# A change to a kernel

A Trainium2 kernel in raw Bass. Each change is traced through the code before it is run; then its result is given, and at the end why.

## The inputs

From the reference program:

~~~python
D_MODEL = 1024
BATCH = 1
SEQ = 2048
DEPTH = 1
DN_HEADS = 4
DN_HEAD_DIM = 128
DN_WIDTH = DN_HEADS * DN_HEAD_DIM
DN_CONV = 5
DN_CHUNK = 64
N_DIR = 2
SWA_Q_HEADS = 8
SWA_KV_HEADS = 2
SWA_HEAD_DIM = 64
SWA_WIDTH = SWA_Q_HEADS * SWA_HEAD_DIM
SWA_KV_WIDTH = SWA_KV_HEADS * SWA_HEAD_DIM
WINDOW = 128
BLOCK = 128
ROPE_THETA = 10000.0
EPS = 1e-6
MIX_WIDTH = DN_WIDTH + SWA_WIDTH
SPLITS = (DN_WIDTH, DN_WIDTH, DN_WIDTH, DN_WIDTH, N_DIR * DN_HEADS, N_DIR * DN_HEADS,
          SWA_WIDTH, SWA_KV_WIDTH, SWA_KV_WIDTH, SWA_WIDTH)
IN_WIDTH = 4 * DN_WIDTH + 2 * N_DIR * DN_HEADS + 2 * SWA_WIDTH + 2 * SWA_KV_WIDTH
CHUNK = 64
N_LEFT_CHUNKS = 8
BAND = (N_LEFT_CHUNKS + 1) * CHUNK
ATT_HEADS = 8
ATT_HEAD_DIM = 64
D_ATT = ATT_HEADS * ATT_HEAD_DIM
D_CONV = D_MODEL // 2
CONV_WIDTH = 3
MAX_REL = 128
N_REL = 2 * MAX_REL + 1
NEG_BIG = -1e30
IN_SIZES = (D_ATT, D_ATT, D_ATT, D_ATT, D_CONV, D_CONV, D_CONV, D_CONV, D_MODEL, D_MODEL)
IN_COLS = sum(IN_SIZES)
def setup_inputs(seed=0):
    out = dict(first_inputs(seed))
    for name, value in second_inputs(seed + 1).items():
        if name != "x":
            out[name + "_2"] = value
    return out
def setup_inputs(seed=0):
    import zlib
    import numpy as np
    out = dict(_drawn_inputs(seed))
    spreads = {}
    factors = {'norm_w': 3.812,
     'dn_out_norm_w': 19.309,
     'swa_q_norm_w': 8.0,
     'swa_k_norm_w': 8.0,
     'swa_sinks': 8.0,
     'rel_bias_2': 64.0,
     'conv_b_2': 64.0,
     'norm_g_2': 8.0,
     'w_att_out_2': 5.694}
    for name, (base, spread) in spreads.items():
        noise = np.random.default_rng([zlib.crc32(name.encode()), seed]).standard_normal(out[name].shape)
        drawn = base * np.exp(spread * noise) if base else spread * noise
        out[name] = __import__('jax').numpy.asarray(drawn.astype(out[name].dtype))
    for name, factor in factors.items():
        out[name] = (out[name] * factor).astype(out[name].dtype)
    return out
~~~

## The kernel

This version passes the check below. Parts that the changes do not touch are left out, as marked.

~~~python
from contextlib import ExitStack
import numpy as np
import concourse.bass as bass
from concourse import mybir
F32 = mybir.dt.float32
F32R = mybir.dt.float32r
I32 = mybir.dt.int32
ALU = mybir.AluOpType
ACT = mybir.ActivationFunctionType
AX_X = mybir.AxisListType.X
P = 128
SEQ = 2048
TILES = SEQ // P
DM = 1024
KT = DM // P
EPS = 1e-6
NCOL = 512
GROUPS = SEQ // NCOL
DN_HEADS = 4
DN_W = DN_HEADS * P
DN_TAPS = 5
DN_TILES = 3 * DN_W // P
GATES = 8
ROW_COLS = 784
ROW_GROUP = ROW_COLS // 2
BETA_AT = 0
SWQ_AT = 16
SWV_AT = SWQ_AT + 640
SW_HEADS = 8
HD = 64
C_ID, C_TRIF, C_TRIB, C_ONES, C_MINF, C_MINB, C_MAXF, C_MAXB = range(8)
# ... lines 32 to 37 stand in the diff
        self.nc, self.name, self.stack, self.used = nc, name, ExitStack(), []
    def __enter__(self):
        self.stack.__enter__()
        return self
    def __exit__(self, *e):
        r = self.stack.__exit__(*e)
        if e[0] is None:
            self.nc.clear_and_free_semaphores(self.used)
            self.nc.all_engine_barrier()
        return r
    def sb(self, name, shape, dt=F32):
        return self.stack.enter_context(self.nc.sbuf_tensor(f"{self.name}_{name}", shape, dt))
    def ps(self, name, shape):
        return self.stack.enter_context(self.nc.psum_tensor(f"{self.name}_{name}", shape, F32))
    def sem(self, name):
        self.used.append(self.nc.alloc_semaphore(f"{self.name}_{name}"))
        engines = (self.nc.gpsimd, self.nc.scalar, self.nc.vector, self.nc.tensor, self.nc.sync)
        engines[len(self.used) % len(engines)].sem_inc(self.used[-1], START)
        return self.used[-1]
    def sems(self, name, n):
        return [self.sem(f"{name}{i}") for i in range(n)]
def split_products(nc, out, parts, first=True, last=True):
    n = len(parts)
    for i, (ah, al, bh, bl) in enumerate(parts):
        nc.tensor.matmul(out, ah, bh, start=(first and i == 0), stop=False)
        nc.tensor.matmul(out, ah, bl, start=False, stop=False)
        mm = nc.tensor.matmul(out, al, bh, start=False, stop=(last and i == n - 1))
    return mm
def of_pair(j, t):
    return 2 * j + t, t % 2, j + t // 2
def tile_pairs(eng, step, peel=1):
    H = TILES // 2
    with eng.Fori(0, H - peel) as j:
        for t in range(2):
            step(j, t, 2 * peel + 1 - t)
    for j in range(H - peel, H):
        for t in range(2):
            step(j, t, TILES - 1 - (2 * j + t))
def norm_transpose(nc, name, x, norm_row, consts, hi, lo):
    with Ctx(nc, name) as c:
        S = range(4)
# ... lines 79 to 96 left out
        N = TILES // 4
        def pairs(eng, step, first=lambda: None):
# ... lines 99 to 107 left out
        def _(sp):
            for s in S:
                sp.dma_start(xb[s][:], x[s]).then_inc(x_in[s], 16)
                if s == 1:
                    sp.dma_start(wrow[:], norm_row.to_broadcast([P, DM])).then_inc(w_in, 16)
# ... lines 113 to 119 left out
        def _(act):
            def roots(j, p):
                q = p % 2
                for e, (s, u, at) in enumerate(slots(j, p)):
                    act.wait_ge(x_in[s], 16 * u + 16 + START)
                    act.wait_ge(turned[s], u + START)
                    nc.scalar.activation(xs[s][:], xb[s][:], ACT.Square,
                                         accum_out=stat[q][:, 0, e:e + 1]).then_inc(sumsq[q], 1)
# ... lines 128 to 138 left out
        def _(dve):
            def norms(j, p):
# ... lines 141 to 143 left out
                nc.vector.tensor_scalar(stat[q][:, 1, :], stat[q][:, 0, :], 1.0 / DM, EPS, ALU.mult,
                                        ALU.add).then_inc(var_ready[q], 1)
# ... lines 146 to 162 left out
        def _(pe):
            pe.wait_ge(const_in, 16 + START)
            with pe.Fori(0, N) as j:
                for s in S:
                    pe.wait_ge(xs_ready[s], j + 1 + START)
                    pe.wait_ge(lo_ready[s], j + START)
                    for k in range(KT):
                        at = slice(k * P, (k + 1) * P)
# ... lines 171 to 177 left out
def feature_tile(nc, out, whi, wlo, hi, lo):
    for g in range(GROUPS):
        at = slice(g * NCOL, (g + 1) * NCOL)
        mm = split_products(nc, out[:, at], [(whi[:, k, :], wlo[:, k, :], hi[:, k, at], lo[:, k, at])
                                             for k in range(KT)])
    return mm
def project_conv(nc, w_tiles, conv_w, hi, lo, out):
    PAD = DN_TAPS // 2
    with Ctx(nc, "pc") as c:
# ... lines 187 to 201 left out
        N = DN_TILES // 2
# ... lines 203 to 239 left out
        def _(dve):
# ... lines 241 to 244 left out
            def step(j, more):
                for s in range(2):
# ... lines 247 to 250 left out
                    for t in range(1, DN_TAPS):
                        dve.wait_ge(tap_done[s], j * DN_TAPS + t + START)
                        nc.vector.scalar_tensor_tensor(
                            out=acc[s][:], in0=pre[s][:, t:t + SEQ], scalar=taps[s][:, t:t + 1],
                            in1=acc[s][:], op0=ALU.mult, op1=ALU.add).then_inc(tap_done[s], 1)
# ... lines 256 to 273 left out
def project_rows(nc, name, w_groups, n_groups, width, hi, lo, out, func=ACT.Copy):
    with Ctx(nc, name) as c:
# ... lines 276 to 278 left out
        ob = [c.sb(f"ob{s}", [P, width]) for s in range(2)]
# ... lines 280 to 288 left out
        pieces = [slice(a * KT // 4, (a + 1) * KT // 4) for a in range(4)]
        @block.sync
        def _(sp):
            def store(g, t):
                sp.wait_ge(copied[t % 2], g * H + t // 2 + 1 + START)
                sp.dma_start(out[t, :, bass.ds(g * width, width)], ob[t % 2][:]).then_inc(stored[t % 2], 16)
# ... lines 295 to 310 left out
        def _(act):
            with act.Fori(0, n_groups) as g:
# ... lines 313 to 317 left out
                for t in range(TILES):
# ... lines 319 to 321 left out
                    nc.scalar.activation(ob[s][:], pp[s][:, 0:width], func).then_inc(copied[s], 1)
# ... lines 323 to 330 left out
        def _(pe):
            with pe.Fori(0, n_groups) as g:
                for t in range(TILES):
                    s = t % 2
                    at = slice(t * P, (t + 1) * P)
# ... lines 336 to 343 left out
def delta_prepare(nc, consts, qkv, pack):
    W = DN_W
    with Ctx(nc, "dp") as c:
# ... lines 347 to 461 left out
        def _(dve):
            def front(j, t, front_waits=True):
# ... lines 464 to 467 left out
                nc.vector.reduce_sum(norm[:, 3, :], sq[:].rearrange("p (m t) -> p m t", m=8), AX_X).then_inc(
                    summed, 1)
                dve.wait_ge(summed, i + 1 + START)
                nc.vector.tensor_scalar(norm[:, 0, :], norm[:, 3, :], EPS, None, ALU.add).then_inc(eps_added, 1)
# ... lines 472 to 481 left out
                for part, frm in ((0, 4), (1, 0)):
                    ins = nc.vector.tensor_tensor(
                        out[s][:, part, :].rearrange("p (h t) -> p h t", h=4),
                        qk[s][:, frm * P:(frm + 4) * P].rearrange("p (h t) -> p h t", h=4),
                        norm[:, 2, frm:frm + 4].unsqueeze(2).to_broadcast([P, 4, P]), ALU.mult)
                ins.then_inc(normed[s], 1)
# ... lines 488 to 493 left out
def delta_gates(nc, consts, rows, dt_bias, a_log, gates):
    N = TILES * GATES
    with Ctx(nc, "dg") as c:
        logits = c.sb("logits", [P, TILES, 2 * GATES])
        tri = c.sb("tri", [P, 3, P])
        bias = c.sb("bias", [P, GATES])
# ... lines 500 to 502 left out
        neg = c.sb("neg", [P, TILES, GATES])
# ... lines 504 to 521 left out
        def _(sp):
# ... lines 523 to 527 left out
            sp.dma_start(bias[:], dt_bias.to_broadcast([P, GATES])).then_inc(loaded, 16)
            sp.dma_start(alog[:], a_log.to_broadcast([P, GATES])).then_inc(loaded, 16)
# ... lines 530 to 536 left out
        def _(act):
            act.wait_ge(loaded, 80 + START)
            nc.scalar.activation(beta[:], logits[:, :, 0:GATES], ACT.Sigmoid).then_inc(act_step, 1)
            nc.scalar.activation(rate[:], alog[:], ACT.Exp).then_inc(act_step, 1)
            act.wait_ge(dve_step, 3 + START)
            nc.scalar.activation(e[:], low[:], ACT.Exp).then_inc(act_step, 1)
# ... lines 543 to 546 left out
            nc.scalar.activation(ecum[:], cum[:], ACT.Exp).then_inc(act_step, 1)
            for d in range(2):
                nc.scalar.activation(pk[:, d, :, G_EREST, :], rest[:, :, 4 * d:4 * d + 4], ACT.Exp)
                act_ins = nc.scalar.activation(
                    pk[:, d, :, G_ETOT, :],
                    sums[:, 1, 0:N].rearrange("p (t g) -> p t g", g=GATES)[:, :, 4 * d:4 * d + 4], ACT.Exp)
# ... lines 553 to 556 left out
        def _(dve):
            bc = [P, TILES, GATES]
            dve.wait_ge(loaded, 80 + START)
            nc.vector.tensor_tensor(x[:], logits[:, :, GATES:2 * GATES], bias[:].unsqueeze(1).to_broadcast(bc),
                                    ALU.add).then_inc(dve_step, 1)
            dve.wait_ge(dve_step, 1 + START)
            nc.vector.tensor_scalar(neg[:], x[:], -1.0, None, ALU.mult).then_inc(dve_step, 1)
            dve.wait_ge(dve_step, 2 + START)
            nc.vector.tensor_tensor(low[:], x[:], neg[:], ALU.min).then_inc(dve_step, 1)
            dve.wait_ge(act_step, 3 + START)
            nc.vector.tensor_scalar(e[:], e[:], 1.0, None, ALU.add).then_inc(dve_step, 1)
            dve.wait_ge(act_step, 4 + START)
            nc.vector.scalar_tensor_tensor(out=soft[:], in0=x[:], scalar=0.0, in1=ln[:], op0=ALU.max,
                                           op1=ALU.add).then_inc(dve_step, 1)
            dve.wait_ge(dve_step, 5 + START)
            nc.vector.tensor_tensor(g[:], soft[:], rate[:].unsqueeze(1).to_broadcast(bc), ALU.mult).then_inc(
# ... lines 573 to 581 left out
            for d in range(2):
                at = slice(4 * d, 4 * d + 4)
# ... lines 584 to 591 left out
        def _(pe):
            pe.wait_ge(dve_step, 7 + START)
            cums = sums[:, 0, 0:N].rearrange("p (t g) -> p t g", g=GATES)
            for d in range(2):
                at = slice(4 * d, 4 * d + 4)
# ... lines 597 to 599 left out
def delta_scan(nc, consts, level_masks, pack, gates, o):
    W = DN_W
    NL = len(LEVELS) - 1
    last = TILES - 1
    with Ctx(nc, "ds") as c:
# ... lines 605 to 609 left out
        D = range(2)
# ... lines 611 to 626 left out
        ob = [c.sb(f"ob{d}", [P, W]) for d in D]
# ... lines 628 to 656 left out
        waited = c.sem("waited")
# ... lines 658 to 665 left out
        def _(sp):
# ... lines 667 to 670 left out
            def step(i, more):
# ... lines 672 to 677 left out
                for d in D:
                    sp.wait_ge(o_copied[d], i + 1 + START)
                    sp.dma_start(o[d, tile_of(d, i)], ob[d][:]).then_inc(stored[d], 16)
# ... lines 681 to 695 left out
        def _(pool):
            def gate(i, d, dst, part, kind):
                nc.gpsimd.tensor_tensor(dst[:], heads(pk[d][:, part, :]),
                                        gt[d][:, kind, :].unsqueeze(2).to_broadcast([P, 4, P]),
# ... lines 700 to 705 left out
            def chunk(i, more):
# ... lines 707 to 713 left out
                for d in D:
                    pool.wait_ge(gated[d], 4 * i + 4 + START)
                    pool.wait_ge(state_done[d], i + START)
                    pool.sem_inc(pool_waited, 1)
# ... lines 718 to 727 left out
        def _(dve):
            dve.wait_ge(const_in, 80 + START)
            id4 = ident[:].unsqueeze(1).to_broadcast([P, 4, P])
# ... lines 731 to 736 left out
            def row_operand(i, d):
                dve.wait_ge(pack_in[d], 32 * i + 32 + START)
                dve.wait_ge(row_done[d], i + START)
                nc.vector.tensor_tensor(tri_g[d][:], tri[:, d, :].unsqueeze(1).to_broadcast([P, 4, P]),
                                        gt[d][:, G_G, :].unsqueeze(2).to_broadcast([P, 4, P]),
                                        ALU.mult).then_inc(row_rhs[d], 1)
            def differences(i, d):
                dve.wait_ge(row_done[d], i + 1 + START)
                dve.wait_ge(a_t_done[d], i + START)
                for h in range(4):
                    at = slice(h * P, (h + 1) * P)
# ... lines 748 to 750 left out
                    ins = nc.vector.scalar_tensor_tensor(out=dec[d][:, 1, h, :], in0=ps[d][:, 3, at],
                                                         scalar=gt[d][:, G_CUM, h:h + 1], in1=valid[:, d, :],
                                                         op0=ALU.subtract, op1=ALU.min)
                ins.then_inc(diff_done[d], 1)
            def first_level(i, d):
                dve.wait_ge(decay_done[d], 2 * i + 2 + START)
                for h in range(4):
                    ins = nc.vector.scalar_tensor_tensor(out=neg_m[d][:, h, :], in0=pk[d][:, 3, h * P:(h + 1) * P],
                                                         scalar=gt[d][:, G_NBETA, h:h + 1],
                                                         in1=dec[d][:, 0, h, :], op0=ALU.mult, op1=ALU.mult)
                ins.then_inc(m_done[d], 1)
                dve.wait_ge(m_done[d], i + 1 + START)
                dve.sem_inc(waited, 1)
                nc.vector.copy_predicated(t1[d][:], masks[:, (1 - d) * len(LEVELS), :].unsqueeze(1).to_broadcast(
                    [P, 4, P]), neg_m[d][:]).then_inc(t1_done[d], 1)
            def chunk(i, more):
                for n in range(NL):
                    for d in D:
                        dve.wait_ge(y_done[d], i * NL + n + 1 + START)
                        dve.sem_inc(waited, 1)
                        nc.vector.copy_predicated(
                            z[d][:, n], masks[:, d * len(LEVELS) + n + 1, :].unsqueeze(1).to_broadcast([P, 4, P]),
# ... lines 773 to 782 left out
                for d in D:
# ... lines 784 to 787 left out
                    for h in range(4):
                        ins = nc.vector.scalar_tensor_tensor(out=state[d][:, h, :], in0=state[d][:, h, :],
                                                             scalar=etot[d][:, h:h + 1],
                                                             in1=ps[d][:, 1, h * P:(h + 1) * P],
                                                             op0=ALU.mult, op1=ALU.add)
                    ins.then_inc(state_done[d], 1)
# ... lines 794 to 803 left out
        def _(act):
            def decays(i, d):
                act.wait_ge(diff_done[d], i + 1 + START)
                nc.scalar.activation(dec[d][:, 0], dec[d][:, 0], ACT.Exp, scale=-1.0).then_inc(decay_done[d], 1)
                nc.scalar.activation(dec[d][:, 1], dec[d][:, 1], ACT.Exp).then_inc(decay_done[d], 1)
            def chunk(i, more):
# ... lines 810 to 827 left out
                for d in D:
                    act.wait_ge(o_done[d], i + 1 + START)
                    act.wait_ge(stored[d], 16 * i + START)
                    nc.scalar.copy(ob[d][:], ps[d][:, 3, :]).then_inc(o_copied[d], 1)
# ... lines 832 to 837 left out
        def _(pe):
            pe.wait_ge(const_in, 80 + START)
            pe.wait_ge(preset, 2 * (2 + NL) + START)
            cols = [slice(h * P, (h + 1) * P) for h in range(4)]
# ... lines 842 to 912 left out
def rope_rows(nc, consts, rows, norm_row, cos, sin, out):
    NH = 10
    W = NH * HD
    with Ctx(nc, "rr") as c:
        ident = c.sb("ident", [P, P])
        wrow = c.sb("wrow", [P, NH, HD])
        S = range(2)
        x = [c.sb(f"x{s}", [P, NH, HD]) for s in S]
        cs = [c.sb(f"cs{s}", [P, 2, HD]) for s in S]
        sq = [c.sb(f"sq{s}", [P, NH, HD]) for s in S]
        st = [c.sb(f"st{s}", [P, 4, NH]) for s in S]
        xn = [c.sb(f"xn{s}", [P, NH, HD]) for s in S]
        xw = [c.sb(f"xw{s}", [P, NH, HD]) for s in S]
        xc = [c.sb(f"xc{s}", [P, NH, HD]) for s in S]
        xr = [c.sb(f"xr{s}", [P, NH, HD]) for s in S]
# ... lines 928 to 944 left out
        def _(sp):
# ... lines 946 to 954 left out
            sp.dma_start(wrow[:], norm_row.to_broadcast([P, W]).rearrange("p (h d) -> p h d", h=NH)).then_inc(
# ... lines 956 to 963 left out
        def _(pool):
# ... lines 965 to 969 left out
            def step(j, t, follow):
# ... lines 971 to 976 left out
                for a, b in ((0, 32), (32, 0)):
                    nc.gpsimd.tensor_tensor(xr[s][:, :, a:a + 32], xw[s][:, :, b:b + 32],
                                            cs[s][:, 1, a:a + 32].unsqueeze(1).to_broadcast([P, NH, 32]),
# ... lines 980 to 983 left out
        def _(dve):
            def sums(j, t):
                i, s, u = of_pair(j, t)
                dve.wait_ge(m["squared"][s], u + 1 + START)
                nc.vector.reduce_sum(st[s][:, 0, :], sq[s][:], AX_X).then_inc(m["summed"][s], 1)
                dve.wait_ge(m["summed"][s], u + 1 + START)
                nc.vector.tensor_scalar(st[s][:, 1, :], st[s][:, 0, :], 1.0 / HD, EPS, ALU.mult,
                                        ALU.add).then_inc(m["eps_added"][s], 1)
            def norm(j, t):
# ... lines 993 to 996 left out
                nc.vector.tensor_tensor(xn[s][:], x[s][:], st[s][:, 3, :].unsqueeze(2).to_broadcast([P, NH, HD]),
# ... lines 998 to 1003 left out
                nc.vector.tensor_tensor(xc[s][:], xw[s][:], cs[s][:, 0, :].unsqueeze(1).to_broadcast([P, NH, HD]),
                                        ALU.mult).then_inc(m["cosed"][s], 1)
            def rotate(j, t):
# ... lines 1007 to 1010 left out
                nc.vector.tensor_tensor(y[s][:, 0:4, :].rearrange("p a (g d) -> p g a d", g=2),
                                        xc[s][:, 0:8, :].rearrange("p (g a) d -> p g a d", g=2),
                                        xr[s][:, 0:8, :].rearrange("p (g a) d -> p g a d", g=2), ALU.add)
                nc.vector.tensor_tensor(y[s][:, 4, :].rearrange("p (g d) -> p g d", g=2), xc[s][:, 8:10, :],
                                        xr[s][:, 8:10, :], ALU.add).then_inc(m["rotated"][s], 1)
# ... lines 1016 to 1026 left out
                i, s, u = of_pair(j, t)
                act.wait_ge(m["eps_added"][s], u + 1 + START)
                nc.scalar.activation(st[s][:, 2, :], st[s][:, 1, :], ACT.Sqrt).then_inc(m["rooted"][s], 1)
            def step(j, t, follow):
                i, s, u = of_pair(j, t)
                if follow > 0:
                    root(j, t + 1)
                act.wait_ge(m["turned"][s], u + 1 + START)
                act.wait_ge(m["stored"][s], 16 * u + START)
                nc.scalar.copy(yt[s][:].rearrange("p a t -> p (a t)"), pt[s][:, 0:5 * P]).then_inc(m["copied"][s], 1)
                act.wait_ge(m["copied"][s], u + 1 + START)
                act.dma_start(out[i], yt[s][:]).then_inc(m["stored"][s], 16)
            root(0, 0)
            tile_pairs(act, step)
        @block.tensor
        def _(pe):
            pe.wait_ge(const_in, 32 + START)
            with pe.Fori(0, H) as j:
                for s in S:
                    pe.wait_ge(m["rotated"][s], j + 1 + START)
                    pe.wait_ge(m["copied"][s], j + START)
                    for a in range(5):
                        mm = nc.tensor.transpose(pt[s][:, a * P:(a + 1) * P], y[s][:, a, :], ident[:])
                    mm.then_inc(m["turned"][s], 1)
def attention(nc, name, consts, load_tile, n_kt, bias_of, bias_shape, load_bias, sink_rows, head_at, shapes, span, out,
              ahead_load=None):
    nq, nk_tiles, vw = shapes
    first, end, ahead = span
    scale = float(HD) ** -0.5
    S = range(2)
    with Ctx(nc, name) as c:
        ident = c.sb("ident", [P, P])
        bias = c.sb("bias", bias_shape)
        sink = c.sb("sink", [P, 2, 8])
        qr = c.sb("qr", [P, nq, SEQ])
        kr = c.sb("kr", [P, nk_tiles, SEQ])
        vr = c.sb("vr", [P, TILES, vw])
# ... lines 1064 to 1070 stand in the diff
        den = [c.sb(f"den{s}", [P, 4, 8]) for s in S]
        ob = [c.sb(f"ob{s}", [P, 8, HD]) for s in S]
        bank = 512 if n_kt * P <= 512 else 1024
        s_ps = [c.ps(f"s{s}", [P, bank]) for s in S]
        t_ps = c.ps("t", [P, 1024])
        o_ps = [c.ps(f"o{half}", [P, 4, P]) for half in S]
# ... lines 1077 to 1090 stand in the diff
        weighed = c.sem("weighed")
        sink_diff = c.sems("sink_diff", 2)
        sink_exp = c.sems("sink_exp", 2)
        den_sum = c.sems("den_sum", 2)
        den_inv = c.sems("den_inv", 2)
        normed = c.sems("normed", 2)
        half_done = c.sems("half_done", 2)
        stored = c.sems("stored", 2)
        block = c.stack.enter_context(nc.Block())
        sinks = sink_rows is not None
        n_const = 2 + 2 * sinks
        LD = load_tile.n_dma
        def wait(eng, sem, count):
            if not (isinstance(count, int) and count <= 0):
                eng.wait_ge(sem, count + START)
        def fixed(t):
            lo = max(0, t + ahead + 1 - n_kt)
            n = min(TILES, t + ahead + 1) - lo
            return t, t // 2, t % 2, lo, n, (n_kt - (t + ahead + 1 - lo)) * P
        def in_loop(j, t):
            return 2 * j + t, j + t // 2, t % 2, 2 * j + (t + ahead + 1 - n_kt), n_kt, 0
        def program(eng, tile, flush=None):
            for t in range(first):
                tile(fixed(t - 1) if t else None, fixed(t), fixed(t + 1))
            with eng.Fori(0, (end - first) // 2) as j:
                for t in (first, first + 1):
                    tile(in_loop(j, t - 1), in_loop(j, t), in_loop(j, t + 1))
            for t in range(end, TILES):
                tile(fixed(t - 1), fixed(t), fixed(t + 1) if t + 1 < TILES else None)
            if flush:
                flush(fixed(TILES - 1))
        def lagged(before, now, h, lag):
            return (now, h - lag) if h >= lag else (before, h - lag + 8)
        @block.sync
        def _(sp):
            load_tile(sp, 0, qr, kr, vr, tile_in)
            sp.dma_start(ident[:], consts[:, C_ID * P:(C_ID + 1) * P]).then_inc(const_in, 16)
            load_bias(sp, bias).then_inc(const_in, 16)
            if sinks:
                for a in range(2):
                    sp.dma_start(sink[:, a, :], sink_rows.to_broadcast([P, 8])).then_inc(const_in, 16)
            with sp.Fori(1, TILES) as t:
                sp.wait_ge(tile_in, t * (LD * 16) + START)
                load_tile(sp, t, qr, kr, vr, tile_in)
            if ahead_load:
                sp.dma_start(ahead_load[0], ahead_load[1]).then_inc(ahead_in, 16)
                sp.wait_ge(ahead_in, 16 + START)
            for s in S:
                sp.wait_ge(stored[s], 16 * TILES // 2 + START)
        def tile_loaded(eng, t):
            if isinstance(t, int):
                eng.wait_ge(tile_in, LD * 16 * min(TILES, t + ahead + 1) + START)
            else:
                eng.wait_ge(tile_in, t * (LD * 16) + LD * 16 * (ahead + 1) + START)
        @block.gpsimd
        def _(pool):
            def tile(before, now, after):
                t, u, s, lo, n, b0 = now
                tile_loaded(pool, t)
                wait(pool, weighed, 8 * (t - 1))
                pool.sem_inc(pool_waited, 1)
                nc.gpsimd.tensor_copy(q[s][:], qr[:, :, bass.ds(t * P, P)]).then_inc(qv_staged[s], 1)
                nc.gpsimd.tensor_copy(v[s][:, 0:n, :], vr[:, bass.ds(lo, n), :]).then_inc(qv_staged[s], 1)
            program(pool, tile)
        @block.tensor
        def _(pe):
            pe.wait_ge(const_in, 16 * n_const + START)
            def scores(now, h):
                t, u, s, lo, n, b0 = now
                N = 8 * t + h
# ... lines 1161 to 1167 stand in the diff
                    w = min(512, n * P - a)
                    mm = nc.tensor.matmul(s_ps[h % 2][:, a:a + w], q[s][rows, qi, :], k[s][rows, ki, a:a + w],
                                          start=True, stop=True)
                mm.then_inc(scored, 1)
            def turn(now, h):
                t, u, s, lo, n, b0 = now
                N = 8 * t + h
                pe.wait_ge(exp_done, N + 1 + START)
                wait(pe, pt_copied, N)
                for a in range(n):
                    mm = nc.tensor.transpose(t_ps[:, a * P:(a + 1) * P], pr[h % 2][:, a * P:(a + 1) * P], ident[:])
                mm.then_inc(turned, 1)
            def values(now, h):
                t, u, s, lo, n, b0 = now
                N = 8 * t + h
# ... lines 1183 to 1192 stand in the diff
                    scores(now, h)
                    for lag, work in ((2, turn), (3, values)):
                        which, hh = lagged(before, now, h, lag)
                        if which:
                            work(which, hh)
            def flush(last):
                turn(last, 6)
                values(last, 5)
                turn(last, 7)
                values(last, 6)
                values(last, 7)
            program(pe, tile, flush)
        @block.vector
        def _(dve):
            def stage_k(now, a):
                t, u, s, lo, n, b0 = now
                if a == 0:
                    tile_loaded(dve, t)
                nc.vector.tensor_copy(k[s][:, a, 0:n * P], kr[:, a, bass.ds(lo * P, n * P)]).then_inc(k_staged[s], 1)
            def denominators(now):
                t, u, s, lo, n, b0 = now
                dve.wait_ge(exp_done, 8 * t + 8 + START)
                if sinks:
                    dve.wait_ge(sink_exp[s], u + 1 + START)
                    nc.vector.tensor_tensor(den[s][:, 0, :], den[s][:, 0, :], den[s][:, 2, :], ALU.add).then_inc(
                        den_sum[s], 1)
                    dve.wait_ge(den_sum[s], u + 1 + START)
                nc.vector.reciprocal(den[s][:, 3, :], den[s][:, 0, :]).then_inc(den_inv[s], 1)
                dve.wait_ge(den_inv[s], u + 1 + START)
            def finish(now, half):
                t, u, s, lo, n, b0 = now
# ... lines 1224 to 1243 stand in the diff
                for h in range(8):
# ... lines 1245 to 1260 stand in the diff
                        denominators(before)
                        finish(before, 0)
                    if h == 4 and before:
                        finish(before, 1)
                    if after and 4 <= h < 4 + nk_tiles:
                        stage_k(after, h - 4)
            def flush(last):
                if sinks:
                    sink_minus_max(last)
                denominators(last)
                finish(last, 0)
# ... lines 1272 to 1295 stand in the diff
                act.wait_ge(turned, N + 1 + START)
                wait(act, weighed, N - 1)
                nc.scalar.copy(prt[h % 2][:, 0:n * P], t_ps[:, 0:n * P]).then_inc(pt_copied, 1)
            def sink_exponent(now):
                t, u, s, lo, n, b0 = now
                act.wait_ge(sink_diff[s], u + 1 + START)
                nc.scalar.activation(den[s][:, 2, :], den[s][:, 1, :], ACT.Exp).then_inc(sink_exp[s], 1)
            def store(now):
                t, u, s, lo, n, b0 = now
                act.wait_ge(normed[s], u + 1 + START)
                act.dma_start(out[t].rearrange("p (h d) -> p h d", h=8), ob[s][:]).then_inc(stored[s], 16)
            def tile(before, now, after):
                for h in range(8):
                    which, hh = lagged(before, now, h, 2)
                    if which:
                        copy_turned(which, hh)
                    exponent(now, h)
                    if h == 1 and sinks and before:
                        sink_exponent(before)
                    if h == 6 and before:
                        store(before)
            def flush(last):
                copy_turned(last, 6)
                copy_turned(last, 7)
                if sinks:
                    sink_exponent(last)
                store(last)
            program(act, tile, flush)
def mix_output(nc, consts, delta_o, norm_row, sw_o, gate_rows, raw, x, out):
    W = DN_W
    with Ctx(nc, "mo") as c:
        S = range(2)
        ident = c.sb("ident", [P, P])
        wrow = c.sb("wrow", [P, P])
        whi = c.sb("whi", [P, KT, DM], F32R)
        wlo = c.sb("wlo", [P, KT, DM], F32R)
        of = [c.sb(f"of{s}", [P, 2, W]) for s in S]
# ... lines 1333 to 1358 left out
        def _(sp):
# ... lines 1360 to 1368 left out
            sp.dma_start(wrow[:], norm_row.to_broadcast([P, P])).then_inc(const_in, 16)
# ... lines 1370 to 1377 left out
        def _(pool):
            with pool.Fori(0, H) as j:
                for s in S:
                    pool.wait_ge(m["rows_in"][s], 64 * j + 64 + START)
                    nc.gpsimd.tensor_tensor(of[s][:, 0, :], of[s][:, 0, :], of[s][:, 1, :], ALU.add).then_inc(
# ... lines 1383 to 1387 left out
        def _(dve):
            def rows(j, t):
# ... lines 1390 to 1392 left out
                nc.vector.reduce_sum(st[s][:, 0, :], of[s][:, 1, :].rearrange("p (h d) -> p h d", h=4), AX_X).then_inc(
                    m["summed"][s], 1)
                dve.wait_ge(m["summed"][s], u + 1 + START)
                nc.vector.tensor_scalar(st[s][:, 1, :], st[s][:, 0, :], 1.0 / P, EPS, ALU.mult, ALU.add).then_inc(
# ... lines 1397 to 1400 left out
                nc.vector.tensor_tensor(mix[s][:, 0:W].rearrange("p (h d) -> p h d", h=4),
                                        of[s][:, 0, :].rearrange("p (h d) -> p h d", h=4),
                                        st[s][:, 3, :].unsqueeze(2).to_broadcast(h4), ALU.mult).then_inc(
# ... lines 1404 to 1406 left out
                nc.vector.tensor_tensor(mv, mv, wrow[:].unsqueeze(1).to_broadcast(h4), ALU.mult).then_inc(
# ... lines 1408 to 1416 left out
            def step(j, t, follow):
# ... lines 1418 to 1424 left out
                nc.vector.tensor_tensor(xin[s][:], pp[s][:], xin[s][:], ALU.add).then_inc(m["added"][s], 1)
            for a in range(4):
                at = slice(a * KT // 4, (a + 1) * KT // 4)
# ... lines 1428 to 1436 left out
        def _(act):
# ... lines 1438 to 1453 left out
            for a in range(4):
                at = slice(a * KT // 4, (a + 1) * KT // 4)
# ... lines 1456 to 1486 left out
def project_features(nc, name, w_tiles, n_tiles, hi, lo, out, func):
    with Ctx(nc, name) as c:
        raw, whi, wlo = weight_tiles(c)
        S = range(2)
        ob = [c.sb(f"ob{s}", [P, SEQ]) for s in S]
# ... lines 1492 to 1499 left out
        N = n_tiles // 2
        @block.sync
        def _(sp):
            def step(j, more):
# ... lines 1504 to 1507 left out
                for s in S:
                    sp.wait_ge(copied[s], j + 1 + START)
                    sp.dma_start(out[2 * j + s], ob[s][:]).then_inc(stored[s], 16)
# ... lines 1511 to 1518 left out
        def _(act):
# ... lines 1520 to 1522 left out
            def step(j, more):
                for s in S:
# ... lines 1525 to 1528 left out
                    nc.scalar.activation(ob[s][:], pp[s][:], func).then_inc(copied[s], 1)
# ... lines 1530 to 1548 left out
def project_gated_conv(nc, w_tiles, conv_w, hi, lo, out):
    PAD = 2
    with Ctx(nc, "gc") as c:
        raw, whi, wlo = weight_tiles(c)
        S = range(2)
# ... lines 1554 to 1573 left out
        N = 4
# ... lines 1575 to 1618 left out
        def _(dve):
# ... lines 1620 to 1628 left out
            def step(i, more):
# ... lines 1630 to 1636 left out
                nc.vector.tensor_scalar(acc[:], gu[:, 0:SEQ], cw[:, bass.ds(i, 1), 0].rearrange("p a -> p a"),
                                        cw[:, bass.ds(i, 1), 3].rearrange("p a -> p a"), ALU.mult,
                                        ALU.add).then_inc(conv_done, 1)
                for t in (1, 2):
                    dve.wait_ge(conv_done, 3 * i + t + START)
                    nc.vector.scalar_tensor_tensor(out=acc[:], in0=gu[:, t:t + SEQ], scalar=cw[:, bass.ds(i, 1), t],
                                                   in1=acc[:], op0=ALU.mult, op1=ALU.add).then_inc(conv_done, 1)
# ... lines 1644 to 1667 left out
def merge_branches(nc, consts, att_o, z_rows, yconv, w_att, w_conv, sig, out):
    K4 = 4
    with Ctx(nc, "mb") as c:
        S = range(2)
# ... lines 1672 to 1716 left out
        with ExitStack() as first:
# ... lines 1718 to 1749 left out
            def _(act):
                for k in range(K4):
                    act.dma_start(cr[k], yconv[k]).then_inc(c_in[k], 16)
                for half in range(2):
                    with act.Fori(half * H // 2, (half + 1) * H // 2) as j:
# ... lines 1755 to 1758 left out
                    for k in (2 * half, 2 * half + 1):
# ... lines 1760 to 1763 left out
            def _(dve):
                for half in range(2):
                    with dve.Fori(half * H // 2, (half + 1) * H // 2) as j:
# ... lines 1767 to 1771 left out
                    for k in (2 * half, 2 * half + 1):
# ... lines 1773 to 1800 left out
        def _(pe):
            def emit(i, s):
                pe.wait_ge(w_lo, i + 1 + START)
                for out_ps, h, l, k0, done, free in ((pa, ahi, alo, 0, prod_a, a_done), (pc, chi, clo, K4, prod_c, c_done)):
                    pe.wait_ge(free, i + START)
                    for g in range(GROUPS):
                        at = slice(g * NCOL, (g + 1) * NCOL)
# ... lines 1808 to 1820 left out
        def _(dve):
            def step(i, s, more):
# ... lines 1823 to 1832 left out
                nc.vector.tensor_tensor(yb[:], ya[:], yb[:], ALU.add).then_inc(m_done, 1)
# ... lines 1834 to 1838 left out
def final_output(nc, m_fm, w_out, x, norm_row, out):
    with Ctx(nc, "fo") as c:
        S = range(2)
# ... lines 1842 to 1869 left out
        def _(sp):
# ... lines 1871 to 1883 left out
            for a in range(4):
                at = slice(a * KT // 4, (a + 1) * KT // 4)
                sp.dma_start(raw[:, at, :], w_out[:, at, :]).then_inc(w_in[a], 16)
            load_m(sp, 0, 1)
            sp.dma_start(wrow[:], norm_row.to_broadcast([P, DM])).then_inc(const_in, 16)
# ... lines 1889 to 1894 left out
        def _(act):
# ... lines 1896 to 1900 left out
            def step(j, t, follow):
# ... lines 1902 to 1906 left out
                nc.scalar.activation(y[s][:], total[s][:], ACT.Square, accum_out=st[s][:, 0:1]).then_inc(
# ... lines 1908 to 1911 left out
            for a in range(4):
                at = slice(a * KT // 4, (a + 1) * KT // 4)
# ... lines 1914 to 1917 left out
        def _(dve):
# ... lines 1919 to 1923 left out
            def step(j, t, follow):
# ... lines 1925 to 1929 left out
                nc.vector.tensor_tensor(total[s][:], pp[s][:], xin[s][:], ALU.add).then_inc(m["added"][s], 1)
                dve.wait_ge(m["squared"][s], u + 1 + START)
                nc.vector.tensor_scalar(st[s][:, 1:2], st[s][:, 0:1], 1.0 / DM, EPS, ALU.mult,
                                        ALU.add).then_inc(m["eps_added"][s], 1)
# ... lines 1934 to 1939 left out
            for a in range(4):
                at = slice(a * KT // 4, (a + 1) * KT // 4)
# ... lines 1942 to 1960 left out
def build(nc, d, out, scratch, stage=lambda name: True):
# ... lines 1962 to 1969 left out
    if stage("dense1"):
        with nc.sbuf_tensor("h_hi", [P, KT, SEQ], F32R) as hi, nc.sbuf_tensor("h_lo", [P, KT, SEQ], F32R) as lo:
# ... lines 1972 to 1995 left out
    if stage("dense2"):
        with nc.sbuf_tensor("h2_hi", [P, KT, SEQ], F32R) as hi, nc.sbuf_tensor("h2_lo", [P, KT, SEQ], F32R) as lo:
            norm_transpose(nc, "n2", x1, d["norm_g"], d["consts"], hi, lo)
            project_features(nc, "pq", d["w_qk2"], 8, hi, lo, qk_fm, ACT.Copy)
            project_rows(nc, "pv", d["w_v2"], 1, 512, hi, lo, v_rows)
            project_rows(nc, "pz", d["w_z2"], 1, 512, hi, lo, z_rows, ACT.Silu)
            project_gated_conv(nc, d["w_gc2"], d["conv2"], hi, lo, yconv_fm)
            project_features(nc, "ps", d["w_sig2"], 16, hi, lo, sig_fm, ACT.Sigmoid)
    if stage("ca"):
        chunk_attention(nc, d, qk_fm, v_rows, att_o)
    if stage("merge"):
        merge_branches(nc, d["consts"], att_o, z_rows, yconv_fm, d["w_att2"], d["w_conv2"], sig_fm, m_fm)
    if stage("final"):
        final_output(nc, m_fm, d["w_out2"], x1, d["final_norm"], out)
def chunk_attention(nc, d, qk_fm, v_rows, out):
    def load_tile(sp, t, qr, kr, vr, sem):
        at = bass.ds(t * P, P)
        sp.dma_start(qr[:, :, at], qk_fm[0:4, :, at].rearrange("m p t -> p m t")).then_inc(sem, 16)
        sp.dma_start(kr[:, :, at], qk_fm[4:8, :, at].rearrange("m p t -> p m t")).then_inc(sem, 16)
        sp.dma_start(vr[:, bass.ds(t, 1), :], v_rows[t].unsqueeze(1)).then_inc(sem, 16)
    load_tile.n_dma = 3
    attention(nc, "ca", d["consts"], load_tile, 5, lambda bias, h: bias[:, h, :], [P, 8, 5 * P],
              lambda sp, bias: sp.dma_start(bias[:], d["rel_bias"]), None,
              lambda h: (h // 2, h // 2, h % 2, HD * h), (4, 4, 512), (5, TILES - 1, 0), out)
def window_attention(nc, d, rope_fm, rows, out, ahead_load):
    def load_tile(sp, t, qr, kr, vr, sem):
        at = bass.ds(t * P, P)
        sp.dma_start(qr[:, :, at], rope_fm[t, :, 0:4, :]).then_inc(sem, 16)
        sp.dma_start(kr[:, :, at], rope_fm[t, :, 4:5, :]).then_inc(sem, 16)
        sp.dma_start(vr[:, bass.ds(t, 1), :], rows[t, :, SWV_AT:SWV_AT + P].unsqueeze(1)).then_inc(sem, 16)
    load_tile.n_dma = 3
    attention(nc, "wa", d["consts"], load_tile, 3, lambda bias, h: bias, [P, 3 * P],
              lambda sp, bias: sp.dma_start(bias[:], d["consts"][:, C_BAND * P:(C_BAND + 3) * P]), d["sinks"],
              lambda h: (h % 4, 0, h // 4, 64 * (h // 4)), (4, 1, P), (2, TILES - 2, 1), out,
              ahead_load)
def host_layout(inputs):
    a = {k: np.asarray(v) for k, v in inputs.items()}
    w, w2 = a["w_in"][0], a["w_in_2"][0]
    nq = 3 * DN_W
# ... lines 2035 to 2042 stand in the diff
    m = []
    for flip in (False, True):
        for b in LEVELS:
            R, C = r[:, None] // b, r[None, :] // b
            k = (R % 2 == 0) & (C == R + 1)
            m.append(k.T if flip else k)
    inv_freq = np.float32(10000.0) ** (-np.arange(0, HD, 2, dtype=np.float32) / HD)
    ang = np.arange(SEQ, dtype=np.float32)[:, None] * inv_freq[None, :]
    ang = np.concatenate([ang, ang], axis=1)
    sign = np.where(np.arange(HD) < HD // 2, -1, 1).astype(np.float32)
    rel = np.clip(r[:, None] + 4 * P - np.arange(5 * P)[None, :], -128, 128) + 128
    rel_bias = np.ascontiguousarray(a["rel_bias_2"][0][:, rel].transpose(1, 0, 2))
    rel_bias[64:, :, 0:64] = -1e30
    rel_bias[:64, :, 576:] = -1e30
    def tiles_of(m):
        return groups(m, P)
    def groups(m, width):
        k = m.shape[0] // P
        return np.ascontiguousarray(m.reshape(k, P, m.shape[1] // width, width).transpose(2, 1, 0, 3))
    return {
        "x": a["x"].reshape(TILES, P, DM),
        "norm_w": a["norm_w"].reshape(1, DM),
        "w_fm1": np.ascontiguousarray(w[:, :nq].reshape(KT, P, DN_TILES, P).transpose(2, 1, 0, 3)),
        "w_gate1": groups(np.concatenate([w[:, nq:nq + 512], w[:, -512:]], axis=1), 512),
        "w_rows1": groups(w[:, nq + 512:-512], ROW_GROUP),
        "rope_norm": np.concatenate([np.tile(a["swa_q_norm_w"][0], 8), np.tile(a["swa_k_norm_w"][0], 2)]).reshape(1, 640),
        "dn_norm": a["dn_out_norm_w"].reshape(1, P),
        "w_out1": groups(a["w_out"][0], DM)[0],
        "norm_g": a["norm_g_2"].reshape(1, DM),
        "w_qk2": tiles_of(w2[:, 0:1024]),
        "w_v2": groups(w2[:, 1024:1536], 512),
        "w_z2": groups(w2[:, 1536:2048], 512),
        "w_gc2": np.ascontiguousarray(tiles_of(w2[:, 2048:4096]).reshape(4, 4, P, KT, P)[[1, 2, 0, 3]].transpose(
            1, 0, 2, 3, 4)).reshape(16, P, KT, P),
        "conv2": np.ascontiguousarray(np.concatenate([a["conv_w_2"][0], a["conv_b_2"]], axis=0).reshape(
            4, 4, P).transpose(2, 1, 0)),
        "w_sig2": tiles_of(w2[:, 4096:]),
# ... lines 2080 to 2084 left out
        "cos": np.cos(ang).reshape(TILES, P, HD).astype(np.float32),
        "sin": (np.sin(ang) * sign).reshape(TILES, P, HD).astype(np.float32),
        "sinks": a["swa_sinks"].reshape(1, 8),
        "conv1": np.ascontiguousarray(a["dn_conv_w"][0].T).reshape(DN_TILES, P, DN_TAPS),
# ... lines 2089 to 2091 left out
        "level_masks": np.stack(m, axis=1).astype(np.int32),
# ... lines 2093 to 2106 left out
~~~

## The check

Each version is built for the chip and then run in the instruction-level simulator with its race detector on. The run must end, and the outputs must be finite and agree with the reference within bounds. A version can fail by a data race, a semaphore race, a deadlock, NaN or inf, wrong values, a read of memory that it has not written, or a refusal by the build. The simulator fills memory that was never written with NaN and refuses most reads of bytes that still belong to an earlier tile.

## Change 1, to the kernel above

~~~diff
--- before.py
+++ after.py
@@ -32,6 +32,7 @@
 C_BAND = 8
 N_CONST = 11
 LEVELS = (1, 2, 4, 8, 16, 32, 64)
+HUGE = 3e38
 START = 1
 class Ctx:
     def __init__(self, nc, name):
@@ -1064,7 +1065,7 @@
         q = [c.sb(f"q{s}", [P, nq, P]) for s in S]
         k = [c.sb(f"k{s}", [P, nk_tiles, n_kt * P]) for s in S]
         v = [c.sb(f"v{s}", [P, n_kt, vw]) for s in S]
-        sc = [c.sb(f"sc{s}", [P, n_kt * P]) for s in S]
+        neg = [c.sb(f"neg{s}", [P, n_kt * P]) for s in S]
         pr = [c.sb(f"pr{s}", [P, n_kt * P]) for s in S]
         prt = [c.sb(f"prt{s}", [P, n_kt * P]) for s in S]
         nmx = [c.sb(f"nmx{s}", [P, 8]) for s in S]
@@ -1077,14 +1078,13 @@
         const_in = c.sem("const_in")
         tile_in = c.sem("tile_in")
         ahead_in = c.sem("ahead_in")
-        sink_neg = c.sem("sink_neg")
+        scaled = c.sem("scaled")
         pool_waited = c.sem("pool_waited")
         qv_staged = c.sems("qv_staged", 2)
         k_staged = c.sems("k_staged", 2)
         scored = c.sem("scored")
-        biased = c.sem("biased")
         max_done = c.sem("max_done")
-        sink_max = c.sem("sink_max")
+        waited = c.sem("waited")
         exp_done = c.sem("exp_done")
         turned = c.sem("turned")
         pt_copied = c.sem("pt_copied")
@@ -1161,7 +1161,7 @@
                 if h == 0:
                     pe.wait_ge(qv_staged[s], 2 * u + 2 + START)
                     pe.wait_ge(k_staged[s], u * nk_tiles + nk_tiles + START)
-                wait(pe, biased, N - 1)
+                wait(pe, max_done, N - 1)
                 qi, ki, g, vi = head_at(h)
                 rows = slice(64 * g, 64 * g + 64)
                 for a in range(0, n * P, 512):
@@ -1183,10 +1183,10 @@
                 pe.wait_ge(pt_copied, N + 1 + START)
                 if h % 4 == 0:
                     wait(pe, half_done[h // 4], t)
-                v0 = head_at(h)[3] // P * P
+                v0 = head_at(h)[3]
                 for a in range(n):
-                    mm = nc.tensor.matmul(o_ps[h // 4][:, h % 4, :], prt[h % 2][:, a * P:(a + 1) * P],
-                                          v[s][:, a, v0:v0 + P], start=(a == 0), stop=(a == n - 1))
+                    mm = nc.tensor.matmul(o_ps[h // 4][:, h % 4, 0:HD], prt[h % 2][:, a * P:(a + 1) * P],
+                                          v[s][:, a, v0:v0 + HD], start=(a == 0), stop=(a == n - 1))
                 mm.then_inc(weighed, 1)
             def tile(before, now, after):
                 for h in range(8):
@@ -1224,20 +1224,16 @@
                 dve.wait_ge(weighed, 8 * t + 4 * half + 4 + START)
                 if half == 0:
                     wait(dve, stored[s], 16 * u)
-                offsets = [head_at(4 * half + i)[3] % P for i in range(4)]
-                step = 1 if len(set(offsets)) == 1 else 2
-                for i in range(step):
-                    at = slice(4 * half + i, 4 * half + 4, step)
-                    ins = nc.vector.tensor_tensor(
-                        ob[s][:, at, :], o_ps[half][:, i::step, offsets[i]:offsets[i] + HD],
-                        den[s][:, 3, at].unsqueeze(2).to_broadcast([P, 4 // step, HD]), ALU.mult)
-                ins.then_inc(half_done[half], 1)
+                at = slice(4 * half, 4 * half + 4)
+                nc.vector.tensor_tensor(ob[s][:, at, :], o_ps[half][:, :, 0:HD],
+                                        den[s][:, 3, at].unsqueeze(2).to_broadcast([P, 4, HD]),
+                                        ALU.mult).then_inc(half_done[half], 1)
                 if half:
                     dve.wait_ge(half_done[half], t + 1 + START)
                     dve.sem_inc(normed[s], 1)
             def sink_minus_max(now):
                 t, u, s, lo, n, b0 = now
-                dve.wait_ge(sink_max, 8 * t + 8 + START)
+                dve.wait_ge(max_done, 8 * t + 8 + START)
                 nc.vector.tensor_tensor(den[s][:, 1, :], nmx[s][:], sink[:, 0, :], ALU.add).then_inc(sink_diff[s], 1)
             def tile(before, now, after):
                 t, u, s, lo, n, b0 = now
@@ -1245,16 +1241,11 @@
                     N = 8 * t + h
                     dve.wait_ge(scored, N + 1 + START)
                     wait(dve, exp_done, N - 1)
-                    nc.vector.scalar_tensor_tensor(out=sc[h % 2][:, 0:n * P], in0=s_ps[h % 2][:, 0:n * P],
-                                                   scalar=scale, in1=bias_of(bias, h)[:, b0:b0 + n * P],
-                                                   op0=ALU.mult, op1=ALU.add).then_inc(biased, 1)
-                    dve.wait_ge(biased, N + 1 + START)
-                    nc.vector.tensor_reduce(nmx[s][:, h:h + 1], sc[h % 2][:, 0:n * P], AX_X, ALU.max,
-                                            negate=True).then_inc(max_done, 1)
-                    if sinks:
-                        dve.wait_ge(max_done, N + 1 + START)
-                        nc.vector.tensor_tensor(nmx[s][:, h:h + 1], nmx[s][:, h:h + 1], sink[:, 1, h:h + 1],
-                                                ALU.min).then_inc(sink_max, 1)
+                    dve.sem_inc(waited, 1)
+                    nc.vector.tensor_tensor_reduce(neg[h % 2][:, 0:n * P], s_ps[h % 2][:, 0:n * P],
+                                                   bias_of(bias, h)[:, b0:b0 + n * P], -scale,
+                                                   sink[:, 1, h:h + 1] if sinks else HUGE, ALU.add, ALU.min,
+                                                   nmx[s][:, h:h + 1]).then_inc(max_done, 1)
                     if h == 0 and sinks and before:
                         sink_minus_max(before)
                     if h == 2 and before:
@@ -1272,24 +1263,25 @@
                 finish(last, 1)
             dve.wait_ge(const_in, 16 * n_const + START)
             if sinks:
-                nc.vector.tensor_scalar(sink[:, 1, :], sink[:, 1, :], -1.0, None, ALU.mult).then_inc(sink_neg, 1)
-                dve.wait_ge(sink_neg, 1 + START)
+                nc.vector.tensor_scalar(sink[:, 1, :], sink[:, 1, :], -1.0, None, ALU.mult).then_inc(scaled, 1)
+            else:
+                nc.vector.tensor_scalar(bias[:], bias[:], 1.0 / scale, None, ALU.mult).then_inc(scaled, 1)
+            dve.wait_ge(scaled, 1 + START)
             for a in range(nk_tiles):
                 stage_k(fixed(0), a)
             program(dve, tile, flush)
         @block.scalar
         def _(act):
             act.wait_ge(const_in, 16 * n_const + START)
-            maximum = sink_max if sinks else max_done
             def exponent(now, h):
                 t, u, s, lo, n, b0 = now
                 N = 8 * t + h
-                act.wait_ge(maximum, N + 1 + START)
+                act.wait_ge(max_done, N + 1 + START)
                 wait(act, turned, N - 1)
                 if h == 0:
                     wait(act, normed[s], u)
-                nc.scalar.activation(pr[h % 2][:, 0:n * P], sc[h % 2][:, 0:n * P], ACT.Exp, bias=nmx[s][:, h:h + 1],
-                                     accum_out=den[s][:, 0, h:h + 1]).then_inc(exp_done, 1)
+                nc.scalar.activation(pr[h % 2][:, 0:n * P], neg[h % 2][:, 0:n * P], ACT.Exp, bias=nmx[s][:, h:h + 1],
+                                     scale=-1.0, accum_out=den[s][:, 0, h:h + 1]).then_inc(exp_done, 1)
             def copy_turned(now, h):
                 t, u, s, lo, n, b0 = now
                 N = 8 * t + h
@@ -2035,8 +2027,8 @@
     r = np.arange(P)
     low = r[:, None] <= r[None, :]
     big = np.float32(3e38)
-    band = np.concatenate([np.where(r[None, :] >= r[:, None], 0, -big), np.zeros((P, P)),
-                           np.where(r[None, :] <= r[:, None], 0, -big)], axis=1)
+    band = np.concatenate([np.where(r[None, :] >= r[:, None], 0, -big / 16), np.zeros((P, P)),
+                           np.where(r[None, :] <= r[:, None], 0, -big / 16)], axis=1)
     consts = np.concatenate([np.eye(P), low, low.T, np.ones((P, P)), np.where(low, 0, -big),
                              np.where(low.T, 0, -big), np.where((~low), 0, big), np.where(~low.T, 0, big),
                              band], axis=1).astype(np.float32)
~~~

### Trace

1. The hunks, in order.
 - (a) Adds `HUGE = 3e38`.
 - (b) Renames `sc` to `neg`, same shape `[P, n_kt * P]`, two slots.
 - (c) Semaphores: `sink_neg` becomes `scaled`, `biased` goes, and `sink_max` is replaced by `waited`.
 - (d) The `scores` gate moves from `biased` to `max_done`.
 - (e) `values` writes `o_ps[h // 4][:, h % 4, 0:HD]` from `v0:v0 + HD`, with `v0 = head_at(h)[3]`.
 - (f) `finish` becomes one multiply over `o_ps[half][:, :, 0:HD]`.
 - (g) `sink_minus_max` waits on `max_done`.
 - (h) Bias add, max and sink min become one `tensor_tensor_reduce`, preceded by `dve.sem_inc(waited, 1)`.
 - (i) With no sinks, `bias` is scaled in place by `1.0 / scale`.
 - (j) `exponent` waits on `max_done`, reads `neg`, and passes `scale=-1.0`.
 - (k) The host band becomes `-big / 16`.

2. Space and names. `neg` takes the bytes of `sc`, so SBUF does not grow, and the PSUM tensors keep their shapes. The old users of `sc`, `biased`, `sink_max` and `sink_neg` in `attention` all stand in the diff and all are replaced. There is one semaphore fewer.

3. Arithmetic of the new instruction. Its arguments read as out, in0, in1, scale, initial value, op0, op1, accumulator output. That gives `neg = (s + b) * (-scale)` and `nmx = min(initial, min(neg))`. The Trainium skill does not give this instruction's argument order. The rest of the change fits this reading: in `ca` the bias is multiplied by 8, and (s + 8b)·(-0.125) = -(0.125·s + b). The factor is a power of two, so rounding matches the old form barring under- or overflow. The exponent is `exp(-neg + nmx)` = exp(score - max), the old value.

4. Can a mask overflow?
 - In `wa` the band is -3e38/16 = -1.875e37. Adding s and multiplying by -0.125 gives about 2.34e36, finite. The exponential of minus that, plus `nmx`, is 0.
 - In `ca` the mask is -1e30. After the in-place multiply it is -8e30, and the result is 1e30, finite.
 - `HUGE` is 3e38, below the fp32 maximum near 3.4e38.
 - Does a row have an unmasked key? In `ca` tile 0, n = 1 and b0 = 4·128 = 512. Rows 0..63 lose columns 576 and up but keep 512..575; rows 64..127 keep all. In `wa` tile 0, lo = 0, n = 2 and b0 = 128, so the block of zeros is seen. Closed.

5. The sink. `sink[:, 1, :]` is negated once, then serves as the initial value: `nmx = min(-sink, -max)`, the same as the old `ALU.min`. The last writer before the reads is the `tensor_scalar`, with `dve.wait_ge(scaled, 1 + START)` after it. The skill warns that a `[P,1]` scalar written by the preceding Vector instruction can be read stale; this wait covers that. In `ca` the same wait covers the in-place write of `bias`. Its load is covered by `const_in` at 16·2 + START, and DVE alone uses it afterwards. `wa` does not scale its bias: the band is only 0 or a huge value, so a factor of 8 changes nothing visible.

6. Operand legality. in0 is PSUM fp32 and in1 is SBUF fp32, so there is one PSUM tensor input. Output and accumulator are SBUF fp32. SBUF operands start at partition 0, so no quadrant difference arises. The accumulator form is a main instruction plus an accumulator read; does `max_done` cover `nmx`? The increment is attached to the call, as `exp_done` is attached to an activation with `accum_out`. Which of the two carries it is decided by the builder and is not printed. `dve.sem_inc(waited, 1)` follows both waits, as it does before `copy_predicated` in the scan, so the waits are consumed first. Nothing waits on `waited`, so its count of 128 plus START meets no condition.

7. `s_ps` reuse. Head N writes `s_ps[h % 2]` after `max_done >= N - 1 + START`, so the reductions of heads 0..N-2 are done.
 - N = 0 and N = 1: constant counts -1 and 0, skipped; both slots are fresh.
 - N = 2: needs 1, the reduction of head 0, last reader of slot 0.
 - N = 127: needs 126, so head 125 is done.
 The reduction is now the only reader of `s_ps`. Gating on it costs no deadlock, since reduction N-2 needs only `scored` N-1 and `exp_done` N-3. Closed.

8. `neg` reuse. DVE waits `exp_done >= N - 1 + START`, so exponential N-2, the last reader of that slot, is done. ACT waits `max_done >= N + 1 + START` before reading `neg` and `nmx`. In the loop, t is 2j plus an offset and the counts follow 8t + h. Closed.

9. `nmx` with sinks. `sink_minus_max(before)` runs after head 0 of the next tile is issued and waits for 8t + 8 reductions, all of tile t. Head 0 of tile t+1 writes the other slot. At tile t+2 slot s is rewritten. Is the sum's read done? `denominators(t)` waited on `sink_exp`, which ACT raises only after `sink_diff`. The exponentials that read `nmx` there are covered by `exp_done`. Closed.

10. `values`. In `ca`, v0 = 64h, running 0..448, and the slice ends at 512 = `vw`. In `wa`, v0 is 0 or 64 with `vw` = 128. The old code took 128 columns and picked offset `vi % 128`: head 3 in `ca` had v0 = 128, offset 64, hence column 192, and now v0 = 192. Same values. Output is 64 fp32 columns at h%4·128 within one 2 KiB bank.

11. Accumulation bits. `start` on a = 0 clears the bits of the whole bank, earlier heads' columns included. Those heads' chains are finished by then (the loop over `a` is complete for each head), and clearing leaves data intact. Columns 64..127 of each block are never written now; does anything read them? `finish` reads `[:, :, 0:HD]` only, so no NaN is picked up. Closed.

12. `finish`. Output `[P, 4, 64]`, input `[P, 4, 64]`, and denominator broadcast to `[P, 4, HD]` agree. There is one `half_done` increment per call, as before, so `wait(pe, half_done[h // 4], t)` and the wait for t + 1 before `normed` hold. `weighed` at 8t + 4·half + 4 puts all four heads in place, and PE reuses the bank only after `half_done`, so PE and DVE do not meet in it.

13. START increments. Dropping one semaphore shifts which engine raises START for later ones: `exp_done` goes from position 14 to 13, from sync to tensor. Every wait adds START whichever engine raises it, and the same rotation serves every `Ctx`. What orders these against the block's entry is not printed, and no printed line makes one engine special.

14. Weighing. No printed line yields a race, a starved wait or a wrong value. The riskiest new access is ACT's read of `nmx` as bias straight after the fused reduce. It is closed by `act.wait_ge(max_done, N + 1 + START)`. What remains is the builder's treatment of `tensor_tensor_reduce` (argument order, pointer initial value, placement of the increment), and the coherent factor of 8 and sign flip speak for it. The forecast is that the version passes.

Verdict before the run: it passes the check (chance of passing: 83 in 100).

### Result

The version failed with a semaphore race.

~~~text
SemaphoreRace: DVE (I-13118) increments semaphore 110:wa_max_done from 2 to 3 and is not ordered after PE (I-4585)'s wait for it >= 2, which can be met by Activation (I-4423) (incremented it to 1) and also by this update: on hardware the wait may pass after either.
~~~

## Trying a fix

The PE wait for `wa_max_done` >= 2 is head 2's `wait(pe, max_done, N - 1)`: 1 plus START. It means Activation's START, the increment to 1, and head 0's reduction. The update from 2 to 3 is head 1's reduction on DVE. At N = 1 the `exp_done` wait has count 0 and is skipped; `scored` brings nothing from Activation. So head 1 is not ordered after that START: both reductions alone could reach 2. Formerly `dve.wait_ge(biased, N + 1 + START)` held the next increment behind START and earlier ones; hunk (h) deleted it while hunk (d) moved PE to `max_done`. Trace step 13 missed this. A repair must hold each reduction behind the counts before it; a DVE wait does so for both attentions, whichever engine raises START.

~~~diff
--- before.py
+++ after.py
@@ -1242,4 +1242,5 @@
                     dve.wait_ge(scored, N + 1 + START)
                     wait(dve, exp_done, N - 1)
+                    wait(dve, max_done, N)
                     dve.sem_inc(waited, 1)
                     nc.vector.tensor_tensor_reduce(neg[h % 2][:, 0:n * P], s_ps[h % 2][:, 0:n * P],
~~~

Reduction N now follows START and reductions 0..N-1, so no waiter on `max_done` can count it in their place. Count 0 is skipped; head 1 waits for 2, which head 0 and START supply, so no deadlock arises. The wait stands before `dve.sem_inc(waited, 1)`, like the others. The shifted START of `exp_done` reaches ACT through PE's `scored` and DVE's reduction. Left open are the fused instruction's values and `ca`, which the first message may have hidden. Chance of passing: 86 in 100.

The patched version passed the check.

The run confirms that holding DVE on `max_done` ends the race, with every hunk of the change kept; `ca` ran too. The patched version was not run on a chip. "A repair must hold each reduction" overstates: ordering head 1 alone would have been enough, since every wait on `max_done` counts head 0, and from head 2 the `exp_done` wait brings Activation's START. The wait thus adds more order than needed. "`scored` brings nothing from Activation" is too broad: PE's waits bring Activation's STARTs of `const_in` and `qv_staged[0]`, allocated 1st and 6th, but `max_done` is 11th, and its START comes later in Activation's program.

## Why change 1 failed

For a wait for at least a count, an increment that it did not count is safe when ordered after the wait, or after the increments that were counted. START counts as one of them, and `sem` picks its engine by position in the allocation. `biased` too stood 11th, with START from Activation, and DVE's own wait covered that; the old `max_done` stood 12th, with START from DVE itself.

The checker alone objects. Activation adds only 1, so a value of 2 always includes head 0's completion, as the Trainium skill calls VectorE's queue strict FIFO, and head 0 is all PE needs. So the patch supplies the order that the checker asks for; by this argument the unpatched kernel computes the same values on a chip.

The trace in hindsight. Step 7 closed `s_ps` reuse with "N = 2: needs 1, the reduction of head 0". It checked only which reader had finished, not which sets of increments could reach the count. Listing START, head 0 and head 1 there would have shown the race.

Step 13 went wrong with "no printed line makes one engine special". It worked out the shift for `exp_done`, 14 to 13, but not for `max_done`, 12 to 11, which moves START from vector to scalar. START raised by the incrementing engine is ordered by its own program; START raised by another is ordered too once it reaches that engine through a wait, and increments that a wait does not count are also safe when they are ordered after that wait.

Step 2 accounted for `biased` as a name and did not ask what the removed `dve.wait_ge(biased, N + 1 + START)` had ordered. Step 14's "No printed line yields a race" falls with these; what it left open, the builder's treatment of the fused instruction, was not the risk, and the patched version passes with that instruction in place.

To carry over. When a change removes a wait, moves one to another semaphore or shifts the order of semaphore allocation, recompute who raises START and list, for the first waits, every set of increments that can reach the count. Each increment that the wait does not count is safe when ordered after the wait, or after the increments that the wait counts, START among them.
